# Two-layer trunk: gated delta rule, state-space scan, convolutional feed-forward, decode states

A Trainium2 kernel in Tile, and a series of changes to it. Each change is traced through the code, then its result is given.

`run` loads the activations and calls `gdn`, `ffn(0)`, `ssd` and `ffn(1)` over T = 520 columns, 512 of a sequence and 8 of decoding, with features on 128 partitions. `prep` streams weight tiles by DMA and splits each into a high copy on ScalarE and a remainder on VectorE or GpSimd. The sequence is handled in C = 4 chunks of 128 columns; `gdn_decays` and `ssd_group` build matrices of clamped exponential decays, which are multiplied into products from TensorE. Matmul results land in PSUM tiles from `psl` and `pss`, and VectorE or ScalarE evacuates them. Tile derives every semaphore from the tile accesses, and each tag hands out its slots in the order of the code's first writes.

## The inputs

The reference program's inputs, by name, type and shape:

~~~text
x_prompt: float32 [1, 512, 1024]
x_sample: float32 [8, 1, 1024]
cache_gdn_conv: float32 [1, 8, 3, 3072]
state_gdn: float32 [1, 8, 8, 128, 128]
cache_ssd_conv: float32 [1, 8, 3, 3072]
state_ssd: float32 [1, 8, 32, 64, 128]
cache_ffn_conv: float32 [2, 8, 2, 2816]
gdn_w_in: float32 [1, 1024, 4112]
gdn_conv_w: float32 [1, 4, 3072]
gdn_conv_b: float32 [1, 3072]
gdn_a_log: float32 [1, 8]
gdn_dt_bias: float32 [1, 8]
gdn_norm_w: float32 [1, 128]
gdn_w_out: float32 [1, 1024, 1024]
ssd_w_in: float32 [1, 1024, 5152]
ssd_conv_w: float32 [1, 4, 3072]
ssd_conv_b: float32 [1, 3072]
ssd_a_log: float32 [1, 32]
ssd_dt_bias: float32 [1, 32]
ssd_d: float32 [1, 32]
ssd_norm_w: float32 [1, 2048]
ssd_w_out: float32 [1, 2048, 1024]
ffn_w_up: float32 [2, 1024, 5632]
ffn_conv_w: float32 [2, 3, 2816]
ffn_conv_b: float32 [2, 2816]
ffn_w_down: float32 [2, 2816, 1024]
ln1_g: float32 [2, 1024]
ln1_b: float32 [2, 1024]
ln2_g: float32 [2, 1024]
ln2_b: float32 [2, 1024]
~~~

## The kernel

This version passes the check below. Parts that the changes do not touch are left out, as marked.

~~~python
from contextlib import ExitStack
import numpy as np
import concourse.bass as bass
import concourse.tile as tile
from concourse import mybir
from concourse._compat import with_exitstack
F32 = mybir.dt.float32
F32R = mybir.dt.float32r
I32 = mybir.dt.int32
AF = mybir.ActivationFunctionType
ALU = mybir.AluOpType
AX = mybir.AxisListType
PSUM = bass.MemoryType.PSUM
DRAM = bass.MemoryType.DRAM
P = 128
D = 1024
KD = D // P
S = 512
B = 8
T = S + B
HT = T // 2
C = 4
H = 8
DEPTH = 2
ND = 8
NN = 1
NA = 4
NB = 12
GF = 4
SF = 6
HU = 9
HS = 3
NU = 5
DS = 3
NS = 5
KB = 3
FF = 2816
KF = FF // P
SH = 32
G = 4
KI = 16
ALPHA = (2 * DEPTH) ** 0.25
LN_EPS = 1e-5
RMS_EPS = 1e-6
PC = {}
# ... lines 46 to 53 left out
NPC = _n
NROW = 8 + 8 + 32 + 32
SORD = []
# ... lines 57 to 61 left out
SCONV = [x for x in SORD if x[0] != "z"]
def _bc(ap, dims):
    return ap.to_broadcast(dims)
class Net:
    def __init__(self, ctx, tc, a):
        self.tc, self.nc, self.a, self.ctx = tc, tc.nc, a, ctx
        nc = self.nc
        pool = lambda name, bufs=1, **k: ctx.enter_context(tc.tile_pool(name=name, bufs=bufs, **k))
        self.const = pool("const")
        self.wp = pool("wp", 3)
        self.big = pool("big")
        self.up = pool("up", 5)
        self.keep = pool("keep")
        self.psl = pool("psl", 2, space=PSUM)
        self.pss = pool("pss", 1, space=PSUM)
        self.dram = pool("dram", 1, space=DRAM)
        self.spilled = set()
        self.later = []
# ... lines 80 to 82 left out
    def consts(self):
        nc, a, p = self.nc, self.a, self.const
        cn = p.tile([P, 7, P], F32, name="cn")
        nc.sync.dma_start(out=cn, in_=a["consts"])
        self.ident, self.U, self.ones, self.m16, self.bs16, self.bd16, self.last = (cn[:, i, :] for i in range(7))
        self.par = p.tile([P, NPC], F32, name="par")
        nc.sync.dma_start(out=self.par, in_=a["par"])
        self.halves = p.tile([P, 2, B], F32, name="halves")
        nc.vector.memset(self.halves[:, 0], -0.5)
        nc.vector.memset(self.halves[:, 1], 0.5)
        self.mean = p.tile([P, P], F32, name="mean")
        nc.vector.memset(self.mean, 1.0 / D)
    def pcol(self, name, i):
        o = PC[name][0] + i
        return self.par[:, o:o + 1]
    SA = {"kt", "vt", "qt", "kqk", "cb", "bt", "xtk", "sst", "tok", "gcum", "scum", "slast", "str"}
    SC = {"w", "st", "drms", "yd", "mean"}
    SD = {"dks", "vnt", "o", "ot", "yo", "var"}
    SY = {"w", "st"}
    SX = {"xt", "z", "xz", "z64", "x64", "u", "wt"}
    def unit_bank(self):
        self.nb += 1
        if not self.scan and self.nb % 3 == 1:
            return self.pss.tile([P, 512], F32, tag="X", name="psl", bufs=1)[:, :HT]
        return self.psl.tile([P, HT], F32, tag="l", name="psl")
    def sp(self, name):
        if not self.scan and name in self.SA:
            self.na += 1
            return self.pss.tile([P, 512], F32, tag="AY"[self.na % 2], name=name, bufs=1)
        tag = "Y" if self.scanodd and name in self.SY else "A" if name in self.SA else "C" if name in self.SC else "D" if name in self.SD else "X" if name in self.SX and self.odd else "Y" if self.scanodd and name in self.SY else "B"
        return self.pss.tile([P, 512], F32, tag=tag, name=name, bufs=1)
    def plan(self):
# ... lines 115 to 117 left out
        for h in range(H):
            for m in [3 * h, 3 * h + 1, 3 * h + 2] + ([24 + h - ND] if h >= ND else []):
                self._unit("gin", m, full, 8)
        for h in range(max(H - ND, 0), H):
            self._unit("gin", 24 + h, full, 8)
        self._parts("gout", NA, NA, KD, GF)
# ... lines 124 to 136 left out
        self.ready = {}
    def _unit(self, name, m, halves, nk, k0=0, chunk=None, tag=""):
        parts = []
        for k in range(k0, nk, 8):
            n = min(8, nk - k)
            if chunk is None:
                self.chunks.append(("w_" + name, m, k, n, len(self.units)))
                parts.append((len(self.chunks) - 1, 0, k, n))
            else:
                parts.append((len(self.chunks) - 1, chunk, k, n))
        self.units.append((name + tag, m, halves, parts))
    def _tail(self, name, nk, nsplit):
        for m in range(8 - nsplit):
            self._unit(name, m, (0, 1), nk)
        for h in (0, 1):
            for m in range(8 - nsplit, 8):
                self._unit(name, m, (h,), nk)
    def _parts(self, name, nm, ka, kb, nfull):
# ... lines 155 to 157 left out
        for h in (0, 1):
# ... lines 159 to 163 left out
            for m in range(nm):
                if m % per == 0:
                    self.chunks.append(("w_" + name + "b", m // per, 0, (kb - ka) * min(per, nm - m), len(self.units)))
                self._unit(name, m, (h,), kb, ka, chunk=(m % per) * (kb - ka), tag="b")
    def _up(self, l):
        n = f"up{l}"
        for m in range(HU):
            self._unit(n, m, (0,), 8)
        for m in range(5):
            self._unit(n, m, (1,), 8)
        for m in range(KF):
            if m > 0 and m + 4 < KF:
                self._unit(n, m + 4, (1,) if m + 4 < HU else (0, 1), 8)
            self._unit(n, KF + m, (0, 1), 8)
    def lo_pool(self, i):
        name, _, halves, _ = self.units[i]
        return name in ("gin", "sin") and len(halves) == 2 and (name == "gin" or i % 4 != 3)
    def prep(self):
        name, m, k0, kn, i = self.chunks[self.prepped]
        nc = self.nc
        mw = 64 if name in ("w_gba", "w_sdt") else P
        with self.tc.high_priority():
            raw = self.wp.tile([P, 8, P], F32, tag="raw", name="raw", bufs=2)
            nc.sync.dma_start(out=raw.rearrange("p k m -> p (k m)")[:, :kn * mw], in_=self.a[name][m][:, k0 * mw:(k0 + kn) * mw])
            raw = raw.rearrange("p k m -> p (k m)")[:, :kn * mw].rearrange("p (k m) -> p k m", m=mw)
            hi = self.wp.tile([P, 8, P], F32R, tag="hi", name="hi")
            lo = self.wp.tile([P, 8, P], F32R, tag="lo", name="lo")
            eng = nc.gpsimd if self.lo_pool(i) else nc.vector
            step = 8 if name in ("w_gin", "w_sin") else 4
            for k in range(0, kn, step):
                ks = slice(k, min(k + step, kn))
                nc.scalar.copy(out=hi[:, ks, :mw], in_=raw[:, ks, :])
                eng.tensor_tensor(out=lo[:, ks, :mw], in0=raw[:, ks, :], in1=hi[:, ks, :mw].bitcast(F32), op=ALU.subtract)
# ... lines 197 to 221 left out
    def next_name(self):
        return self.units[self.upos][0]
    def new_x(self):
        XH, XL = self.XH, self.XL
        self.src = lambda k: (XH[:, k, :], XL[:, k, :])
    def load_x(self):
        nc = self.nc
        self.prep()
        self.XH = self.big.tile([P, KD, T], F32R, name="XH")
        self.XL = self.big.tile([P, KD, T], F32R, name="XL")
        self.new_x()
        with self.tc.tile_pool(name="x0", bufs=8) as p:
            for k in range(KD):
                with self.tc.high_priority():
                    xt = p.tile([P, T], F32, tag="xf", name="xf")
# ... lines 237 to 239 left out
        self.xd = self.a["xT"]
    def split(self, xf, hi, lo, eng=None):
        nc = self.nc
        nc.scalar.copy(out=hi, in_=xf)
        (eng or nc.gpsimd).tensor_tensor(out=lo, in0=xf, in1=hi.bitcast(F32), op=ALU.subtract)
    def ln_begin(self, pool, R, idx):
        self.R = R
        self.lnp = pool
        self.lni = idx
        self.lnacc = self.lnp.tile([P, T], F32, tag="lnacc", name="lnacc", bufs=1)
        self.lnshift, self.lnsq = (pool.tile([P, T], F32, tag=n, name=n, bufs=1) for n in ("lnshift", "lnsq"))
        self.lnrows = ([], [])
        self.xd_new = None if idx != 1 else self.dram.tile([P, KD, T], F32, tag=f"xd{idx}", name="xd")
    def new_xr(self):
        if self.lni % 2:
            return self.lnp.tile([P, HT], F32, tag="xr", name="xr", bufs=4)
        return self.up.tile([P, 3 + T], F32, tag="u", name="xr")[:, :HT]
    def ln_add(self, xr, out, m, h, ps):
        self.nc.sync.dma_start(out=xr, in_=self.xd[:, m, h * HT:h * HT + HT])
        self.nc.vector.scalar_tensor_tensor(out=out, in0=xr, scalar=ALPHA, in1=ps, op0=ALU.mult, op1=ALU.add)
# ... lines 260 to 309 left out
    def ln_mean(self, name, *xs):
        ps = self.sp(name)[:, :HT]
        for i, x in enumerate(xs):
            self.nc.tensor.matmul(out=ps, lhsT=self.mean, rhs=x, start=i == 0, stop=i == len(xs) - 1)
        return ps
    def ln_square(self, row, hs, first):
        nc = self.nc
        acc = self.lnsq[:, hs]
        sq = acc if first else self.lnp.tile([P, HT], F32, tag="sq", name="sq", bufs=2)
        nc.scalar.activation(out=sq, in_=self.R[:, row, hs], func=AF.Square)
        if not first:
            nc.gpsimd.tensor_tensor(out=acc, in0=acc, in1=sq, op=ALU.add)
    def ln_half(self, h, row):
# ... lines 323 to 325 left out
        rstd = self.lnp.tile([P, HT], F32, tag="rstd", name="rstd", bufs=1)
        sq = self.lnp.tile([P, HT], F32, tag="sq", name="sq", bufs=2)
# ... lines 328 to 330 left out
        with self.tc.high_priority():
            nc.scalar.activation(out=rstd, in_=pm, func=AF.Square)
            pc = self.lnp.tile([P, HT], F32, tag="sq", name="pc", bufs=2)
# ... lines 334 to 365 left out
    def conv(self, u, y, w, wname, bname, i, pre):
        nc = self.nc
        nc.scalar.activation(out=y, in_=u[:, w - 1:w - 1 + T], func=AF.Identity,
                             bias=self.pcol(bname, i), scale=self.pcol(wname, i * w + w - 1))
        for j in range(w - 2, -1, -1):
            nc.vector.scalar_tensor_tensor(out=y[:, :S], in0=u[:, j:j + S], scalar=self.pcol(wname, i * w + j),
                                           in1=y[:, :S], op0=ALU.mult, op1=ALU.add)
        nc.vector.tensor_tensor(out=y[:, S:], in0=y[:, S:], in1=pre, op=ALU.add)
    def first_half(self, w, key, ps, keep):
        nc = self.nc
        if keep:
            u = self.new_u(w)
            nc.scalar.copy(out=u[:, w - 1:w - 1 + HT], in_=ps)
        else:
            t = self.up.tile([P, HT], F32, tag="uh", name="uh", bufs=2)
            nc.scalar.copy(out=t, in_=ps)
            u = self.dram.tile([P, HT], F32, tag="u%s%d" % key, name="ud")
            nc.sync.dma_start(out=u, in_=t)
        self.us[key] = u, keep
    def second_half(self, w, key, ps):
        nc = self.nc
        u, keep = self.us.pop(key)
        if not keep:
            d, u = u, self.new_u(w)
            nc.sync.dma_start(out=u[:, w - 1:w - 1 + HT], in_=d)
        nc.scalar.copy(out=u[:, w - 1 + HT:w - 1 + T], in_=ps)
        return u
    def new_u(self, w):
        u = self.up.tile([P, 3 + T], F32, tag="u", name="u")
        self.nc.gpsimd.memset(u[:, :w - 1], 0.0)
        return u
    def ffn(self, l):
        nc, tc, a = self.nc, self.tc, self.a
        W = 3
        with tc.tile_pool(name=f"ffn{l}", bufs=1) as fp:
            fh = fp.tile([P, KF, T], F32R, name="fh")
            fl = fp.tile([P, KF, T], F32R, name="fl")
            with tc.tile_pool(name=f"up{l}", bufs=1) as p:
                pre, cout = self.conv_setup(p, a["fcache"][:, l], KF, W, "fcw", l * KF)
                ss = {}
                def evac(name, m, h, ps):
                    hs = slice(h * HT, h * HT + HT)
                    if m < KF:
                        if h == 0:
                            self.first_half(W, (name, m), ps, m < NU or m >= HU)
                        else:
                            u = self.second_half(W, (name, m), ps)
                            s = p.tile([P, T], F32, tag="s", name="s", bufs=5)
                            self.conv(u, s, W, "fcw", "fcb", l * KF + m, pre[:, m, :])
                            nc.scalar.activation(out=s, in_=s, func=AF.Silu)
                            nc.gpsimd.tensor_copy(out=cout[:, m, :], in_=u[:, 2 + S - 2:2 + T])
                            ss[m] = s
                            if m > 4:
                                for _ in range(2):
# ... lines 420 to 422 left out
                    else:
                        m -= KF
                        f = p.tile([P, HT], F32, tag="f", name="f", bufs=3)
                        nc.vector.tensor_tensor(out=f, in0=ss[m][:, hs], in1=ps, op=ALU.mult)
                        self.split(f, fh[:, m, hs], fl[:, m, hs])
                while self.next_name() == f"up{l}":
# ... lines 429 to 432 left out
            with tc.tile_pool(name=f"lnf{l}", bufs=1) as lp:
                self.ln_begin(lp, lp.tile([P, KD, T], F32, name="R"), 2 * l + 1)
                while self.upos < len(self.units) and self.next_name() == f"down{l}":
                    self.unit(self.ln_evac)
    def conv_setup(self, p, cache_in, n, w, wname, w0):
        nc = self.nc
        pre = p.tile([P, n, B], F32, name="pre")
        cout = p.tile([P, n, w - 1 + B], F32, name="cout")
        with self.tc.tile_pool(name="cset", bufs=1) as q:
            cache = q.tile([P, n, w - 1, B], F32, name="cache")
# ... lines 443 to 445 left out
            tmp = q.tile([P, n, B], F32, name="pretmp")
# ... lines 447 to 451 left out
    def transpose(self, out, in_, n=P):
        self.nc.tensor.transpose(out=out, in_=in_, identity=self.ident[:n, :n])
    def softplus(self, pool, z, n, tag):
        nc = self.nc
        t = {k: pool.tile([P, n], F32, tag=tag + k, name=tag + k) for k in "ewqr"}
        e, w, q, r = (t[k] for k in "ewqr")
        nc.vector.scalar_tensor_tensor(out=w, in0=z, scalar=-1.0, in1=z, op0=ALU.mult, op1=ALU.min)
        nc.scalar.activation(out=e, in_=w, func=AF.Exp)
        nc.vector.tensor_scalar(out=w, in0=e, scalar1=2.0, scalar2=None, op0=ALU.add)
        nc.vector.reciprocal(out=w, in_=w)
# ... lines 462 to 467 left out
        nc.vector.tensor_tensor(out=r, in0=r, in1=w, op=ALU.mult)
        nc.vector.scalar_tensor_tensor(out=r, in0=z, scalar=0.0, in1=r, op0=ALU.max, op1=ALU.add)
        return r
    def power(self, x, y, which):
        n = x.shape[-1]
        self.nc.gpsimd.tensor_tensor(out=y, in0=x, in1=self.halves[:, which, :n], op=ALU.pow)
    def rsqrt(self, out, ps, eps):
        nc = self.nc
        nc.vector.tensor_scalar(out=out, in0=ps, scalar1=eps, scalar2=None, op0=ALU.add)
        nc.vector.reciprocal(out=out, in_=out)
        nc.scalar.activation(out=out, in_=out, func=AF.Sqrt)
    def tokens(self, pool, raw, name):
        nc = self.nc
        tk = pool.tile([P, C + 1, 64], F32, name=name)
        nc.vector.memset(tk[:, C, :], 0.0)
        ps = self.sp("tok")
        for c in range(C):
            self.transpose(ps[:, c * 64:c * 64 + 64], raw[:, c * P:(c + 1) * P], 64)
        self.transpose(ps[:B, C * 64:C * 64 + 64], raw[:, S:T], 64)
        nc.scalar.copy(out=tk[:, :C, :], in_=ps[:, :C * 64].rearrange("p (c f) -> p c f", f=64))
        nc.scalar.copy(out=tk[:B, C, :], in_=ps[:B, C * 64:C * 64 + 64])
        return tk
    def gdn(self):
        nc, tc, a = self.nc, self.tc, self.a
        W = 4
        with tc.tile_pool(name="gdnr", bufs=1) as rp:
            R = self.R = rp.tile([P, KD, T], F32, name="R")
            pre, cout = self.conv_setup(rp, a["gcache"], 24, W, "gcw", 0)
            self.Xi = rp.tile([P, C, 16], F32, name="Xi")
            nc.sync.dma_start(out=self.Xi, in_=a["xinit"])
            with tc.tile_pool(name="gates", bufs=1) as p:
                self.gdn_gates(rp, p)
            with tc.tile_pool(name="gdn", bufs=1) as p:
                self.Z = [p.tile([P, C, n], F32, name=f"Z{n}") for n in (P, 32)]
                nc.gpsimd.memset(self.Z[0], 0.0)
                us, st = {}, {}
                def evac(name, m, h, ps):
                    if m >= 24:
                        z = self.up.tile([P, HT], F32, tag="uh", name="z", bufs=2)
# ... lines 507 to 517 left out
                    if h == 1:
                        hd, j = divmod(m, 3)
                        if j == 0:
                            st["kq", hd] = p.tile([P, 2, T], F32, tag="kq", name="kq", bufs=3)
# ... lines 522 to 524 left out
                        else:
                            y = st["v", hd] = p.tile([P, T], F32, tag="v", name="v", bufs=2)
# ... lines 527 to 552 left out
                for h in range(H - NN, H):
                    self.gdn_norm(p, h, xs.pop(0))
                for h in range(max(H - ND, 0), H):
                    self.unit(evac)
                nc.sync.dma_start(out=a["o_gconv"], in_=cout)
                self.scan = False
                def first(name, m, h, ps):
                    r = R[:, m, h * HT:h * HT + HT]
                    xr = self.up.tile([P, HT], F32, tag="uh", name="xr", bufs=2)
                    nc.scalar.copy(out=r, in_=ps)
                    nc.sync.dma_start(out=xr, in_=self.xd[:, m, h * HT:h * HT + HT])
                    nc.vector.scalar_tensor_tensor(out=r, in0=xr, scalar=ALPHA, in1=r, op0=ALU.mult, op1=ALU.add)
# ... lines 565 to 571 left out
            with tc.tile_pool(name="lng", bufs=1) as lp:
# ... lines 573 to 575 left out
    def gate_rows(self, q):
        nc = self.nc
        rows = q.tile([P, NROW], F32, name="rows")
        nc.sync.dma_start(out=rows, in_=self.a["rows"].partition_broadcast(P))
        raw = self.up.tile([P, 3 + T], F32, tag="u", name="raw")[:64]
        return raw, rows
    def gdn_gates(self, p, q):
        nc = self.nc
        self.dec = p.tile([P, C, H], F32, name="gdec")
        self.egl = p.tile([P, C, H], F32, name="egl")
        self.beta = p.tile([P, C + 1, H], F32, name="beta")
        self.eg = p.tile([P, C, H], F32, name="eg")
        gc = p.tile([P, C * H], F32, name="gc")
        self.gcum = gc.rearrange("p (c h) -> p c h", h=H)
        self.ngc = p.tile([P, C, H], F32, name="ngc")
        self.dbeta = p.tile([P, H, B], F32, name="dbeta")
        self.deg = self.keep.tile([P, H, B], F32, tag="k1", name="deg")
        self.qd2 = p.tile([P, H, B], F32, name="qd2")
        self.ud = p.tile([P, H, B], F32, name="ud")
        self.kqv = p.tile([P, H, 3, B], F32, name="kqv")
        self.vn = self.keep.tile([P, H, B], F32, tag="k0", name="vn")
        raw, rows = self.gate_rows(q)
        def evac(name, m, h, ps):
            nc.scalar.copy(out=raw[:, h * HT:h * HT + HT], in_=ps[:64])
        self.unit(evac)
        self.gdn_gates2(q, raw, rows, gc)
    def gdn_gates2(self, p, raw, rows, gc):
        nc = self.nc
        tk = self.tokens(p, raw, "gtk")
        NB = (C + 1) * H
        beta = self.beta
        nc.scalar.activation(out=beta, in_=tk[:, :, 0:H], func=AF.Exp, scale=-1.0)
        nc.vector.tensor_scalar(out=beta, in0=beta, scalar1=1.0, scalar2=None, op0=ALU.add)
        nc.vector.reciprocal(out=beta, in_=beta)
        z = p.tile([P, C + 1, H], F32, name="gz")
        nc.vector.tensor_tensor(out=z, in0=tk[:, :, 32:32 + H], in1=_bc(rows[:, None, 0:H], [P, C + 1, H]), op=ALU.add)
        sp = self.softplus(p, z.rearrange("p c h -> p (c h)"), NB, "gsp").rearrange("p (c h) -> p c h", h=H)
        ea = p.tile([P, H], F32, name="gea")
        nc.scalar.activation(out=ea, in_=rows[:, H:2 * H], func=AF.Exp)
        g = p.tile([P, C + 1, H], F32, name="gg")
        nc.vector.scalar_tensor_tensor(out=g, in0=sp, scalar=-1.0, in1=_bc(ea[:, None, :], [P, C + 1, H]),
                                       op0=ALU.mult, op1=ALU.mult)
        ps = self.sp("gcum")
        nc.tensor.matmul(out=ps[:, :C * H], lhsT=self.U, rhs=g[:, :C, :].rearrange("p c h -> p (c h)"), start=True, stop=True)
        nc.vector.tensor_copy(out=gc, in_=ps[:, :C * H])
        nc.vector.tensor_scalar(out=self.ngc.rearrange("p c h -> p (c h)"), in0=gc, scalar1=-1.0, scalar2=None, op0=ALU.mult)
        self.transpose(ps[:C * H, P:2 * P], self.ngc.rearrange("p c h -> p (c h)"))
        gr = p.tile([C * H, P], F32, name="gr")
        nc.vector.tensor_copy(out=gr, in_=ps[:C * H, P:2 * P])
        self.gd = self.dram.tile([H, C, P], F32, name="gd")
        for c in range(C):
            nc.sync.dma_start(out=self.gd[:, c, :], in_=gr[c * H:(c + 1) * H, :])
        glast = p.tile([P, C, H], F32, name="glast")
        nc.tensor.matmul(out=ps[:, 2 * P:2 * P + C * H], lhsT=self.last, rhs=gc, start=True, stop=True)
        nc.vector.tensor_copy(out=glast.rearrange("p c h -> p (c h)"), in_=ps[:, 2 * P:2 * P + C * H])
        nc.vector.tensor_tensor(out=self.dec, in0=glast, in1=self.gcum, op=ALU.subtract)
        nc.scalar.activation(out=self.dec, in_=self.dec, func=AF.Exp)
        nc.scalar.activation(out=self.egl, in_=glast, func=AF.Exp)
        nc.scalar.activation(out=self.eg, in_=self.gcum, func=AF.Exp)
        dd = p.tile([B, 2, H], F32, name="gdd")
        nc.vector.tensor_copy(out=dd[:, 0, :], in_=beta[:B, C, :])
        nc.scalar.activation(out=dd[:, 1, :], in_=g[:B, C, :], func=AF.Exp)
        ddd = self.dram.tile([B, 2, H], F32, name="ddd")
        nc.sync.dma_start(out=ddd, in_=dd)
        db = p.tile([P, B, 2, H], F32, name="gdb")
# ... lines 641 to 643 left out
    def gdn_decays(self, p, h):
        nc = self.nc
        both = p.tile([P, 2, C, P], F32, tag="gbc", name="gbc", bufs=4)
        qe, gbc = both[:, 0], both[:, 1]
        nc.sync.dma_start(out=qe, in_=self.gd[h].rearrange("c t -> (c t)").partition_broadcast(P))
        for c in range(C):
            nc.vector.tensor_scalar(out=gbc[:, c, :], in0=qe[:, c, :], scalar1=self.gcum[:, c, h:h + 1], scalar2=0.0,
                                    op0=ALU.add, op1=ALU.max)
        nc.scalar.activation(out=both, in_=both, func=AF.Exp, scale=-1.0)
        return gbc, qe
    def gdn_head(self, p, h, kq, v, decays):
        nc = self.nc
        E, qe = decays
        M = p.tile([P, C, P], F32, tag="M", name="M", bufs=3)
        ps4 = lambda n: self.sp(n).rearrange("p (c k) -> p c k", k=P)
# ... lines 659 to 662 left out
        ss = p.tile([P, C], F32, tag="ss", name="ss", bufs=2)
        Kd = p.tile([P, C, P], F32, tag="Kd", name="Kd", bufs=4)
        for c in range(C):
            nc.scalar.activation(out=Kd[:, c, :], in_=kt[:, c, :], func=AF.Square, accum_out=ss[:, c:c + 1])
        for c in range(C):
            nc.scalar.mul(out=Kd[:, c, :], in_=kt[:, c, :], mul=self.dec[:, c, h:h + 1])
        nc.vector.tensor_scalar(out=ss, in0=ss, scalar1=1e-6, scalar2=None, op0=ALU.add)
        nb = p.tile([P, C], F32, tag="nb", name="nb", bufs=2)
        nc.vector.reciprocal(out=nb, in_=ss)
        bt = self.beta[:, :C, h]
        nc.vector.scalar_tensor_tensor(out=nb, in0=nb, scalar=-1.0, in1=bt, op0=ALU.mult, op1=ALU.mult)
        Kc = p.tile([P, C - 1, P], F32, tag="Kc", name="Kc", bufs=3)
        nc.vector.tensor_tensor(out=Kc, in0=kt[:, 1:, :], in1=_bc(self.eg[:, 1:, h:h + 1], [P, C - 1, P]), op=ALU.mult)
        for half in range(2):
            ps = self.sp("kqk").rearrange("p (c n) -> p c n", c=2)
            for j in range(2):
                c = 2 * half + j
                nc.tensor.matmul(out=ps[:, j, :], lhsT=kq[:, 0, cs(c)], rhs=kq[:, :, cs(c)], start=True, stop=True)
            hc = slice(2 * half, 2 * half + 2)
            nc.vector.tensor_tensor(out=M[:, hc, :], in0=E[:, hc, :], in1=ps[:, :, :P], op=ALU.mult)
            nc.vector.tensor_tensor(out=E[:, hc, :], in0=E[:, hc, :], in1=ps[:, :, P:], op=ALU.mult)
        nc.gpsimd.tensor_tensor(out=E, in0=E, in1=_bc(self.U[:, None, :], [P, C, P]), op=ALU.mult)
        Xe = p.tile([P, C, P], F32, tag="Xe", name="Xe", bufs=1)
        nc.gpsimd.tensor_tensor(out=Xe, in0=M, in1=_bc(self.bs16[:, None, :], [P, C, P]), op=ALU.mult)
        Ac = p.tile([P, C, 16], F32, tag="Ac", name="Ac", bufs=1)
# ... lines 688 to 690 left out
        Ad = self.dram.tile([8, 16, C, 16], F32, tag=f"Ad{h}", name="Ad")
        nc.sync.dma_start(out=Ad.rearrange("b i c j -> (b i) c j"), in_=Ac)
        Dt = p.tile([P, 1041], F32, tag="D", name="D", bufs=1)
        D = Dt[:, :1024].rearrange("p (i c j) -> p i c j", c=C, j=16)
# ... lines 695 to 697 left out
        rk = p.tile([P, C], F32, tag="rk", name="rk", bufs=2)
        self.power(ss, rk, 1)
        nc.gpsimd.tensor_scalar(out=rk, in0=rk, scalar1=-1.0, scalar2=None, op0=ALU.mult)
# ... lines 701 to 703 left out
        sq = p.tile([P, C], F32, tag="sq", name="sq", bufs=4)
# ... lines 705 to 709 left out
        Vc = p.tile([P, C, P], F32, tag="Vc", name="Vc", bufs=3)
        for c in range(C):
            nc.scalar.mul(out=Vc[:, c, :], in_=vt[:, c, :], mul=rk[:, c:c + 1])
        nc.gpsimd.tensor_tensor(out=qe, in0=kq[:, 1, :S].rearrange("p (c t) -> p c t", t=P), in1=qe, op=ALU.mult)
        X16 = p.tile([P, C, 16], F32, tag="X16", name="X16", bufs=2)
        nc.gpsimd.tensor_copy(out=X16, in_=self.Xi)
        tmp = p.tile([P, 2, C, 16], F32, tag="Xtmp", name="Xtmp", bufs=2)
        pairs = D.rearrange("p (a t) c j -> p a t c j", t=2)
        link = Dt[:, 1:1041].rearrange("p (a r) -> p a r", r=130)[:, :, :64].rearrange("p a (c j) -> p a c j", j=16)[:, :, :, 0]
        fill = p.tile([P, 8, C, 16], F32, tag="Xe", name="fill", bufs=1)
# ... lines 720 to 729 left out
        X = p.tile([P, C, P], F32, tag="X", name="X", bufs=2)
# ... lines 731 to 735 left out
        XT = p.tile([P, C, P], F32, tag="XT", name="XT", bufs=2)
        nc.scalar.copy(out=XT, in_=xp)
        Z = self.Z[0]
# ... lines 739 to 754 left out
        Z = self.Z[1]
        halves = [(slice(b, b + 32), slice(b + 32, b + 64)) for b in (0, 64)]
        ps = self.sp("z")[:, :C * 32].rearrange("p (c k) -> p c k", k=32)
        for q0, q1 in halves:
            for c in range(C):
                nc.tensor.matmul(out=ps[q1, c, :], lhsT=M[q0, c, q1], rhs=X[q0, c, q0], start=True, stop=True)
        for q0, q1 in halves:
            nc.vector.tensor_copy(out=Z[q1], in_=ps[q1])
        ps = self.sp("xz")[:, :2 * C * 32].rearrange("p (t c k) -> p t c k", t=2, k=32)
        for q0, q1 in halves:
            for c in range(C):
                nc.tensor.matmul(out=ps[q0, 1, c, :], lhsT=Z[q1, c, :], rhs=XT[q1, c, q1], start=True, stop=True)
        q0, q1 = halves[0]
        for c in range(C):
            nc.tensor.matmul(out=ps[q1, 0, c, :], lhsT=XT[q1, c, q1], rhs=Z[q1, c, :], start=True, stop=True)
        for q0, q1 in halves:
            nc.vector.tensor_copy(out=XT[q0, :, q1], in_=ps[q0, 1])
        q0, q1 = halves[0]
        nc.scalar.copy(out=X[q1, :, q0], in_=ps[q1, 0])
        ps = self.sp("z64")[:, :C * 64].rearrange("p (c k) -> p c k", k=64)
        for c in range(C):
            nc.tensor.matmul(out=ps[64:, c, :], lhsT=M[:64, c, 64:], rhs=X[:64, c, :64], start=True, stop=True)
        Z = p.tile([P, C, 64], F32, tag="Z64", name="Z64", bufs=1)
# ... lines 778 to 782 left out
        uo = p.tile([P, C, P], F32, tag="uo", name="uo", bufs=3)
# ... lines 784 to 787 left out
        WT = p.tile([P, C - 1, P], F32, tag="WT", name="WT", bufs=3)
# ... lines 789 to 793 left out
        su = p.tile([P, C], F32, tag="su", name="su", bufs=4)
        return dict(h=h, Kd=Kd, WT=WT, QK=E, qe=qe, uo=uo, su=su, sq=sq, S=None)
    def gdn_chunk(self, p, c, x):
        nc = self.nc
# ... lines 798 to 804 left out
        Sn = p.tile([P, P], F32, tag="Sn", name="Sn", bufs=3)
# ... lines 806 to 810 left out
        if c:
            nc.tensor.matmul(out=ps, lhsT=x["qe"][:, c, :], rhs=St, start=True, stop=False)
        nc.tensor.matmul(out=ps, lhsT=x["QK"][:, c, :], rhs=w, start=c == 0, stop=True)
        nc.scalar.copy(out=x["uo"][:, c, :], in_=ps)
# ... lines 815 to 818 left out
    def gdn_norm(self, p, h, x):
        nc = self.nc
        t = p.tile([P, C], F32, tag="nt", name="nt", bufs=2)
        f = p.tile([P, C], F32, tag="nf", name="nf", bufs=2)
        nc.vector.tensor_scalar(out=t, in0=x["sq"], scalar1=RMS_EPS * P, scalar2=RMS_EPS * P * 1e-6, op0=ALU.mult, op1=ALU.add)
        nc.vector.scalar_tensor_tensor(out=t, in0=x["su"], scalar=1.0 / P, in1=t, op0=ALU.mult, op1=ALU.add)
        self.power(t, f, 0)
# ... lines 826 to 832 left out
    def gdn_decode(self, p, h):
        nc = self.nc
        HB = B // 2
        kqv = self.kqv[:, h]
        k, q, vd = (kqv[:, t, :] for t in range(3))
        pr = p.tile([P, 2, B], F32, tag="pr", name="pr", bufs=2)
# ... lines 839 to 844 left out
        rows = p.tile([2 * B, P], F32, tag="vr", name="vr", bufs=2)
        nc.scalar.copy(out=rows, in_=ps[:2 * B, :P])
        dk = p.tile([P, 2, B], F32, tag="dk", name="dk", bufs=2)
        nc.vector.tensor_copy(out=dk, in_=ps[:, P:P + 2 * B].rearrange("p (t b) -> p t b", t=2))
        kr = self.dram.tile([2, B, P], F32, tag=f"kr{h}", name="kr")
        nc.sync.dma_start(out=kr.rearrange("t b d -> (t b) d"), in_=rows)
        ks = p.tile([P, 2, B], F32, tag="ks", name="ks", bufs=2)
        for i in range(2):
            bs = slice(i * HB, i * HB + HB)
            Sd = p.tile([P, HB, P], F32, tag="Sd", name="Sd", bufs=2)
            nc.sync.dma_start(out=Sd, in_=self.a["gstate"][:, h, bs])
            for t in range(2):
                m = p.tile([P, HB, P], F32, tag="kb", name="kb", bufs=KB)
# ... lines 858 to 861 left out
        sm = p.tile([P, 4, B], F32, tag="sm", name="sm", bufs=2)
        rk, t, _, t2 = (sm[:, i, :] for i in range(4))
        vn = self.vn[:, h, :]
        egh, bh = self.deg[:, h, :], self.dbeta[:, h, :]
        nc.vector.tensor_scalar(out=t, in0=ps2[:, 0, :], scalar1=1e-6, scalar2=None, op0=ALU.add)
        self.power(t, rk, 0)
        nc.vector.tensor_tensor(out=t, in0=rk, in1=egh, op=ALU.mult)
        nc.vector.tensor_tensor(out=t, in0=t, in1=ks[:, 0, :], op=ALU.mult)
        nc.vector.tensor_tensor(out=vn, in0=vd, in1=t, op=ALU.subtract)
        nc.vector.tensor_tensor(out=vn, in0=vn, in1=bh, op=ALU.mult)
        nc.vector.tensor_tensor(out=vn, in0=vn, in1=rk, op=ALU.mult)
        u = self.ud[:, h, :]
        nc.vector.tensor_tensor(out=t, in0=ks[:, 1, :], in1=egh, op=ALU.mult)
# ... lines 875 to 878 left out
    def gdn_state(self, p, after, h, i, kr):
        bs = slice(i * B // 2, (i + 1) * B // 2)
        self.state(p, after, self.a["gstate"][:, h, bs], kr[0, bs], self.deg[:, h, bs], self.vn[:, h, bs], self.a["o_gdec"][:, h, bs])
    def state(self, p, after, src, row, decay, col, dst):
        nc = self.nc
        D4 = [P, B // 2, P]
        St = p.tile(D4, F32, tag="Sd", name="Sd", bufs=2)
        nc.gpsimd.tensor_copy(out=St[:, 0, :1], in_=after)
        nc.sync.dma_start(out=St, in_=src)
        t = p.tile(D4, F32, tag="Sr", name="Sr", bufs=2)
# ... lines 889 to 894 left out
    def gdn_decode_norm(self, p, h0, h1):
# ... lines 896 to 898 left out
        t = p.tile([P, n, B], F32, name=f"dnt{h0}")
# ... lines 900 to 907 left out
    def ssd(self):
        nc, tc, a = self.nc, self.tc, self.a
        W = 4
        with tc.tile_pool(name="ssdr", bufs=1) as rp:
            new_y = lambda dt: rp.tile([P, T], dt, tag="y", name="y", bufs=KI + 1)
            Y = [new_y(F32) for _ in range(KI)]
            self.Y = lambda k: Y[k]
            pre, cout = self.conv_setup(rp, a["scache"], 24, W, "scw", 0)
            with tc.tile_pool(name="ssd", bufs=1) as p:
                nc.sync.dma_start(out=a["o_sold"], in_=a["sold"])
                raw = self.up.tile([P, 3 + T], F32, tag="u", name="raw")[:64]
                st = {}
                def evac(name, m, h, ps):
# ... lines 921 to 926 left out
                    if kind == "z":
                        if h == 0:
                            st["z", j] = p.tile([P, T], F32, tag="z", name="z", bufs=2)
# ... lines 930 to 938 left out
                    else:
# ... lines 940 to 942 left out
                        else:
                            y = st[kind] = p.tile([P, T], F32, tag=kind, name=kind, bufs=2)
# ... lines 945 to 953 left out
                early = [self.up.tile([P, 3 + T], F32R, tag="u", name="yh")[:, :T] for _ in range(2)]
# ... lines 955 to 957 left out
                self.xsum = self.dram.tile([P, KD, T], F32, name="xsum")
                def first(name, m, h, ps):
                    t = self.up.tile([P, 3 + T], F32, tag="u", name="xs")[:, :T]
                    xs = t[:, HT:]
                    self.ln_add(t[:, :HT], xs, m, h, ps)
                    nc.sync.dma_start(out=self.xsum[:, m, h * HT:h * HT + HT], in_=xs)
                    self.spilled.add((m, h))
# ... lines 965 to 970 left out
            with tc.tile_pool(name="lns", bufs=1) as lp:
                self.ln_begin(lp, lp.tile([P, KD, T], F32, name="lR"), 2)
# ... lines 973 to 975 left out
    def ssd_gates(self, pp, raw):
        nc = self.nc
        self.acum = pp.tile([P, C, SH], F32, name="acum")
        self.sdec = pp.tile([P, C, SH], F32, name="sdec")
        self.eal = pp.tile([P, C, SH], F32, name="eal")
        self.dt = pp.tile([P, C + 1, SH], F32, name="dt")
        self.ddt = self.keep.tile([P, B, 2, 16], F32, name="ddt")
        self.xdd = self.keep.tile([P, 16, B], F32, name="xdd")
        self.ad = self.dram.tile([SH, C, P], F32, name="ad")
        self.ade = self.dram.tile([SH, C, P], F32, name="ade")
        with self.tc.tile_pool(name="sgate", bufs=1) as p:
            rows = p.tile([P, NROW], F32, name="rows")
            nc.sync.dma_start(out=rows, in_=self.a["rows"].partition_broadcast(P))
            tk = self.tokens(p, raw, "stk")
            N = (C + 1) * SH
            z = p.tile([P, C + 1, SH], F32, name="sz")
# ... lines 992 to 994 left out
            ea = p.tile([P, SH], F32, name="sea")
            nc.scalar.activation(out=ea, in_=rows[:, 48:80], func=AF.Exp)
            da = p.tile([P, C + 1, SH], F32, name="sda")
            nc.vector.scalar_tensor_tensor(out=da, in0=self.dt, scalar=-1.0, in1=_bc(ea[:, None, :], [P, C + 1, SH]),
                                           op0=ALU.mult, op1=ALU.mult)
            ps = self.sp("scum")
            nc.tensor.matmul(out=ps[:, :P], lhsT=self.U, rhs=da[:, :C, :].rearrange("p c h -> p (c h)"), start=True, stop=True)
            ac = self.acum.rearrange("p c h -> p (c h)")
            nc.vector.tensor_copy(out=ac, in_=ps[:, :P])
            ps2 = self.sp("slast")
            nc.tensor.matmul(out=ps2[:, :P], lhsT=self.last, rhs=ac, start=True, stop=True)
            nc.scalar.activation(out=self.eal.rearrange("p c h -> p (c h)"), in_=ps2[:, :P], func=AF.Exp)
            sd = self.sdec.rearrange("p c h -> p (c h)")
            nc.vector.tensor_tensor(out=sd, in0=ps2[:, :P], in1=ac, op=ALU.subtract)
            nc.scalar.activation(out=sd, in_=sd, func=AF.Exp)
            eac = p.tile([P, P], F32, name="eac")
            nc.scalar.activation(out=eac, in_=ac, func=AF.Exp)
            for src, dst, nm in ((ac, self.ad, "a"), (eac, self.ade, "e")):
                ps3 = self.sp("str")
                self.transpose(ps3[:, :P], src)
                row = p.tile([P, P], F32, name="row" + nm)
# ... lines 1016 to 1018 left out
            dd = p.tile([B, 2, 2, 16], F32, name="sdd")
            nc.vector.tensor_copy(out=dd[:, :, 0, :], in_=self.dt[:B, C, :].rearrange("b (i s) -> b s i", s=2))
            nc.scalar.activation(out=dd[:, :, 1, :], in_=da[:B, C, :].rearrange("b (i s) -> b s i", s=2), func=AF.Exp)
            ddd = self.dram.tile([2, B, 2, 16], F32, name="sddd")
            for s in range(2):
                nc.sync.dma_start(out=ddd[s], in_=dd[:, s])
                nc.sync.dma_start(out=self.ddt[64 * s:64 * s + 64], in_=ddd[s].rearrange("b t i -> (b t i)").partition_broadcast(64))
    def ssd_group(self, p, g, Bt, Ct):
        nc, a = self.nc, self.a
        CB = p.tile([P, C, P], F32, tag="CB", name="CB", bufs=2)
        ps = self.sp("cb").rearrange("p (c k) -> p c k", k=P)
        for c in range(C):
            cs = slice(c * P, (c + 1) * P)
            nc.tensor.matmul(out=ps[:, c, :], lhsT=Bt[:, cs], rhs=Ct[:, cs], start=True, stop=True)
        nc.vector.tensor_tensor(out=CB, in0=ps, in1=_bc(self.U[:, None, :], [P, C, P]), op=ALU.mult)
        ps = self.sp("bt").rearrange("p (c k) -> p c k", k=P)
        for c in range(C):
            self.transpose(ps[:, c, :], Bt[:, c * P:(c + 1) * P])
        Bk = p.tile([P, C, P], F32, tag="Bk", name="Bk", bufs=1)
        nc.scalar.copy(out=Bk, in_=ps)
        hs = slice(8 * g, 8 * g + 8)
        xdt = p.tile([P, C, 8, 64], F32, tag="xdt", name="xdt", bufs=1)
# ... lines 1041 to 1049 left out
        for c in range(C):
            xd = p.tile([P, 8, 64], F32, tag="xd", name="xd", bufs=2)
# ... lines 1052 to 1054 left out
            Sn = p.tile([P, 8, 64], F32, tag="Sn", name="Sn", bufs=4)
# ... lines 1056 to 1063 left out
        for q in range(4):
# ... lines 1065 to 1067 left out
            for s in range(2):
                h = h0 + s
                E = p.tile([P, C, P], F32, tag="sE", name="sE", bufs=4)
                nc.sync.dma_start(out=E, in_=self.ad[h].rearrange("c t -> (c t)").partition_broadcast(P))
                for c in range(C):
                    nc.vector.tensor_scalar(out=E[:, c, :], in0=E[:, c, :], scalar1=self.acum[:, c, h:h + 1], scalar2=0.0,
                                            op0=ALU.subtract, op1=ALU.min)
                nc.scalar.activation(out=E, in_=E, func=AF.Exp)
                eng = nc.vector if s else nc.gpsimd
                eng.tensor_tensor(out=E, in0=E, in1=CB, op=ALU.mult)
# ... lines 1078 to 1084 left out
            ea = p.tile([P, S], F32, tag="ea", name="ea", bufs=2)
# ... lines 1086 to 1092 left out
    def ssd_bcast(self, p, g, Bt, Ct):
# ... lines 1094 to 1097 left out
        bc = p.tile([B, 2, P], F32, tag="bc", name="bc", bufs=2)
        nc.scalar.copy(out=bc, in_=ps[:B, :2 * P].rearrange("p (t n) -> p t n", t=2))
        t = p.tile([B, P + 1], F32, tag="bct", name="bct", bufs=2)
        nc.vector.tensor_tensor(out=t[:, :P], in0=bc[:, 0, :], in1=bc[:, 1, :], op=ALU.mult)
        nc.vector.tensor_reduce(out=t[:, P:], in_=t[:, :P], axis=AX.X, op=ALU.add)
        bd = self.dram.tile([2, B, P], F32, tag=f"bd{g}", name="bd")
        for i in range(2):
            nc.sync.dma_start(out=bd[i], in_=bc[:, i, :])
        cd = self.dram.tile([B, 1], F32, tag=f"cd{g}", name="cd")
        nc.sync.dma_start(out=cd, in_=t[:, P:])
        c = p.tile([P, B, P], F32, tag="cbc", name="cbc", bufs=2)
        nc.sync.dma_start(out=c, in_=bd[1].rearrange("b n -> (b n)").partition_broadcast(P))
        d = p.tile([P, B], F32, tag="bcd", name="bcd", bufs=2)
        nc.sync.dma_start(out=d, in_=cd.rearrange("b o -> (b o)").partition_broadcast(P))
        return c, d, bd
    def ssd_decode(self, p, g, q, x, bcs):
        nc, a = self.nc, self.a
        i = 4 * g + q
        HB = B // 2
# ... lines 1117 to 1119 left out
        y = p.tile([P, B], F32, tag="dy", name="dy", bufs=2)
        t = p.tile([P, B], F32, tag="dyt", name="dyt", bufs=2)
        for j in range(2):
            bs = slice(j * HB, j * HB + HB)
            Sd = p.tile([P, HB, P], F32, tag="Sd", name="Sd", bufs=3)
# ... lines 1125 to 1132 left out
    def ssd_state(self, p, after, i, j, bd):
        bs = slice(j * B // 2, (j + 1) * B // 2)
        self.state(p, after, self.a["sstate"][:, i, bs], bd[0][bs], self.ddt[:, bs, 1, i], self.xdd[:, i, bs], self.a["o_sdec"][:, i, bs])
    def ssd_norm(self, p, g):
        nc = self.nc
        sc = float((4 * P) ** -0.5)
        acc = p.tile([P, T], F32, tag="nacc", name="nacc", bufs=1)
        for j in range(4):
            y = self.Y(4 * g + j)
            if j == 0:
                nc.scalar.activation(out=acc, in_=y, func=AF.Square, scale=sc)
            else:
                sq = p.tile([P, T], F32, tag="nsq", name="nsq", bufs=2)
                nc.scalar.activation(out=sq, in_=y, func=AF.Square, scale=sc)
                nc.gpsimd.tensor_tensor(out=acc, in0=acc, in1=sq, op=ALU.add)
        f = p.tile([P, T], F32, tag="nf", name="nf", bufs=1)
# ... lines 1149 to 1156 left out
    def run(self):
        self.load_x()
        self.consts()
        self.gdn()
        self.ffn(0)
        self.ssd()
        self.ffn(1)
@with_exitstack
def trunk_kernel(ctx: ExitStack, tc: tile.TileContext, a: dict):
    Net(ctx, tc, a).run()
def _tiles(w, cols=P):
    k, m = w.shape
    return np.ascontiguousarray(w.reshape(k // P, P, m // cols, cols).transpose(2, 1, 0, 3)).reshape(m // cols, P, -1)
def _blocks(t, k0, k1):
    n = k1 - k0
    per = 8 // n
    r = (t.shape[0] + per - 1) // per
    o = np.zeros((r * per, P, n * P), t.dtype)
    o[:t.shape[0]] = t[:, :, k0 * P:k1 * P]
    return np.ascontiguousarray(o.reshape(r, per, P, n * P).transpose(0, 2, 1, 3)).reshape(r, P, -1)
def _feat(v, width=1):
    v = np.asarray(v)
    lead = v.shape[:-1]
    v = v.reshape(-1, v.shape[-1] // P, P).transpose(2, 1, 0)
    return np.ascontiguousarray(v).reshape((P, v.shape[1]) + lead)
def _gcols():
    order = []
    for h in range(H):
        order += [h, H + h, 2 * H + h]
    return order
def _scols():
    return [{"x": 4 * g + j, "B": KI + g, "C": KI + G + g}[k] for k, g, j in SCONV]
# ... lines 1189 to 1215 left out
    def put(name, v):
        s, w = PC[name]
        par[:, s:s + w] = v.reshape(P, w)
# ... lines 1219 to 1250 left out
OUTS = {
# ... lines 1252 to 1258 left out
    def conv(a, inv, w):
        if inv is not None:
            b = np.empty_like(a)
            b[:, inv] = a
            a = b
        return a.transpose(2, 1, 0).reshape(w - 1 + B, -1)
# ... lines 1265 to 1279 left out
def kernel(**inputs):
# ... lines 1281 to 1284 left out
    for n, v in arrays.items():
        aps[n] = nc.dram_tensor(n, v.shape, mybir.dt.from_np(v.dtype), kind="ExternalInput").ap()
    for n, shape in OUTS.items():
        aps[n] = nc.dram_tensor(n, shape, F32, kind="ExternalOutput").ap()
# ... lines 1289 to 1293 left out
~~~

## The check

Each version is built for the chip and then run in the instruction-level simulator with its race detector on. The run must end, and the outputs must be finite and agree with the reference within bounds. A version can fail by a data race (a PSUM bank conflict among them), a semaphore race, a deadlock, NaN or inf, wrong values, a read of memory that it has not written, or a refusal by the build. The simulator fills memory that was never written with NaN and refuses most reads of bytes that still belong to an earlier tile. Tile gives a tile its slot at its first write; tiles of one tag take their slots in the order in which the code first writes them, while other ready work may be reordered; a deadlock over slots is found when the kernel is built.

## Change 1, to the kernel above

This one passes the check and is taken as given; some later changes start from it.

~~~diff
--- before.py
+++ after.py
@@ -87,9 +87,6 @@
         self.ident, self.U, self.ones, self.m16, self.bs16, self.bd16, self.last = (cn[:, i, :] for i in range(7))
         self.par = p.tile([P, NPC], F32, name="par")
         nc.sync.dma_start(out=self.par, in_=a["par"])
-        self.halves = p.tile([P, 2, B], F32, name="halves")
-        nc.vector.memset(self.halves[:, 0], -0.5)
-        nc.vector.memset(self.halves[:, 1], 0.5)
         self.mean = p.tile([P, P], F32, name="mean")
         nc.vector.memset(self.mean, 1.0 / D)
     def pcol(self, name, i):
@@ -468,9 +465,15 @@
         nc.vector.tensor_tensor(out=r, in0=r, in1=w, op=ALU.mult)
         nc.vector.scalar_tensor_tensor(out=r, in0=z, scalar=0.0, in1=r, op0=ALU.max, op1=ALU.add)
         return r
-    def power(self, x, y, which):
-        n = x.shape[-1]
-        self.nc.gpsimd.tensor_tensor(out=y, in0=x, in1=self.halves[:, which, :n], op=ALU.pow)
+    def rsqrt_small(self, pool, x, y, n, tag):
+        nc = self.nc
+        t = pool.tile([P, n], F32, tag=tag, name=tag, bufs=2)
+        nc.vector.tensor_scalar(out=y.bitcast(I32), in0=x.bitcast(I32), scalar1=-0.5, scalar2=float(0x5F3759DF),
+                                op0=ALU.mult, op1=ALU.add)
+        for _ in range(3):
+            nc.vector.tensor_tensor(out=t, in0=x, in1=y, op=ALU.mult)
+            nc.vector.scalar_tensor_tensor(out=t, in0=t, scalar=-0.5, in1=y, op0=ALU.mult, op1=ALU.mult)
+            nc.vector.scalar_tensor_tensor(out=y, in0=t, scalar=1.5, in1=y, op0=ALU.add, op1=ALU.mult)
     def rsqrt(self, out, ps, eps):
         nc = self.nc
         nc.vector.tensor_scalar(out=out, in0=ps, scalar1=eps, scalar2=None, op0=ALU.add)
@@ -696,8 +699,8 @@
             nc.sync.dma_start(out=D[16 * b:16 * b + 16].rearrange("p i c j -> p (i c j)"),
                               in_=Ad[b].rearrange("i c j -> (i c j)").partition_broadcast(16))
         rk = p.tile([P, C], F32, tag="rk", name="rk", bufs=2)
-        self.power(ss, rk, 1)
-        nc.gpsimd.tensor_scalar(out=rk, in0=rk, scalar1=-1.0, scalar2=None, op0=ALU.mult)
+        self.rsqrt_small(p, ss, rk, C, "rst")
+        nc.vector.scalar_tensor_tensor(out=rk, in0=rk, scalar=-1.0, in1=ss, op0=ALU.mult, op1=ALU.mult)
         qt = ps4("qt")
         for c in range(C):
             self.transpose(qt[:, c, :], kq[:, 1, cs(c)])
@@ -822,7 +825,7 @@
         f = p.tile([P, C], F32, tag="nf", name="nf", bufs=2)
         nc.vector.tensor_scalar(out=t, in0=x["sq"], scalar1=RMS_EPS * P, scalar2=RMS_EPS * P * 1e-6, op0=ALU.mult, op1=ALU.add)
         nc.vector.scalar_tensor_tensor(out=t, in0=x["su"], scalar=1.0 / P, in1=t, op0=ALU.mult, op1=ALU.add)
-        self.power(t, f, 0)
+        self.rsqrt_small(p, t, f, C, "nst")
         uo = x["uo"]
         (nc.vector if h >= 6 else nc.gpsimd).tensor_tensor(out=uo, in0=uo, in1=_bc(f[:, :, None], [P, C, P]), op=ALU.mult)
         ps = self.sp("ot").rearrange("p (c k) -> p c k", k=P)
@@ -864,7 +867,7 @@
         vn = self.vn[:, h, :]
         egh, bh = self.deg[:, h, :], self.dbeta[:, h, :]
         nc.vector.tensor_scalar(out=t, in0=ps2[:, 0, :], scalar1=1e-6, scalar2=None, op0=ALU.add)
-        self.power(t, rk, 0)
+        self.rsqrt_small(p, t, rk, B, "rsd")
         nc.vector.tensor_tensor(out=t, in0=rk, in1=egh, op=ALU.mult)
         nc.vector.tensor_tensor(out=t, in0=t, in1=ks[:, 0, :], op=ALU.mult)
         nc.vector.tensor_tensor(out=vn, in0=vd, in1=t, op=ALU.subtract)
~~~

## Change 2, on top of change 1

~~~diff
--- before.py
+++ after.py
@@ -650,8 +650,7 @@
         qe, gbc = both[:, 0], both[:, 1]
         nc.sync.dma_start(out=qe, in_=self.gd[h].rearrange("c t -> (c t)").partition_broadcast(P))
         for c in range(C):
-            nc.vector.tensor_scalar(out=gbc[:, c, :], in0=qe[:, c, :], scalar1=self.gcum[:, c, h:h + 1], scalar2=0.0,
-                                    op0=ALU.add, op1=ALU.max)
+            nc.scalar.activation(out=gbc[:, c, :], in_=qe[:, c, :], func=AF.Relu, bias=self.gcum[:, c, h:h + 1])
         nc.scalar.activation(out=both, in_=both, func=AF.Exp, scale=-1.0)
         return gbc, qe
     def gdn_head(self, p, h, kq, v, decays):
@@ -682,8 +681,8 @@
                 c = 2 * half + j
                 nc.tensor.matmul(out=ps[:, j, :], lhsT=kq[:, 0, cs(c)], rhs=kq[:, :, cs(c)], start=True, stop=True)
             hc = slice(2 * half, 2 * half + 2)
-            nc.vector.tensor_tensor(out=M[:, hc, :], in0=E[:, hc, :], in1=ps[:, :, :P], op=ALU.mult)
-            nc.vector.tensor_tensor(out=E[:, hc, :], in0=E[:, hc, :], in1=ps[:, :, P:], op=ALU.mult)
+            nc.vector.scalar_tensor_tensor(out=M[:, hc, :], in0=E[:, hc, :], scalar=1.0, in1=ps[:, :, :P], op0=ALU.min, op1=ALU.mult)
+            nc.vector.scalar_tensor_tensor(out=E[:, hc, :], in0=E[:, hc, :], scalar=1.0, in1=ps[:, :, P:], op0=ALU.min, op1=ALU.mult)
         nc.gpsimd.tensor_tensor(out=E, in0=E, in1=_bc(self.U[:, None, :], [P, C, P]), op=ALU.mult)
         Xe = p.tile([P, C, P], F32, tag="Xe", name="Xe", bufs=1)
         nc.gpsimd.tensor_tensor(out=Xe, in0=M, in1=_bc(self.bs16[:, None, :], [P, C, P]), op=ALU.mult)
@@ -1073,11 +1072,9 @@
                 E = p.tile([P, C, P], F32, tag="sE", name="sE", bufs=4)
                 nc.sync.dma_start(out=E, in_=self.ad[h].rearrange("c t -> (c t)").partition_broadcast(P))
                 for c in range(C):
-                    nc.vector.tensor_scalar(out=E[:, c, :], in0=E[:, c, :], scalar1=self.acum[:, c, h:h + 1], scalar2=0.0,
-                                            op0=ALU.subtract, op1=ALU.min)
-                nc.scalar.activation(out=E, in_=E, func=AF.Exp)
-                eng = nc.vector if s else nc.gpsimd
-                eng.tensor_tensor(out=E, in0=E, in1=CB, op=ALU.mult)
+                    nc.scalar.activation(out=E[:, c, :], in_=E[:, c, :], func=AF.Relu, scale=-1.0, bias=self.acum[:, c, h:h + 1])
+                nc.scalar.activation(out=E, in_=E, func=AF.Exp, scale=-1.0)
+                nc.vector.tensor_tensor(out=E, in0=E, in1=CB, op=ALU.mult)
                 for c in range(C):
                     nc.tensor.matmul(out=yd[64 * s:64 * s + 64, c * P:(c + 1) * P], lhsT=xdt[:, c, 2 * q + s, :], rhs=E[:, c, :],
                                      start=True, stop=True)
~~~

The change moves the clamped decay differences in `gdn_decays` and `ssd_group` to ScalarE `Relu`, adds a minimum with 1.0 in `gdn_head`, and puts every `CB` product on VectorE. Two things are to be checked: whether the signs of `scale` and `bias` around `Relu` and `Exp` reproduce the former decays in `E`, and whether the `gbc` and `sE` slots are still released in an order that builds.

In `gdn_decays` the former pair added `self.gcum[:, c, h:h + 1]` and took the maximum with 0.0. The Trainium skill, "ScalarE: Activation LUTs", gives an activation as func of scale times input plus bias. With no scale passed, `Relu` yields max(qe + gcum, 0), the same value. In `ssd_group`, let a be the loaded row: the former decay was exp(min(a - acum, 0)). `scale=-1.0` with `bias=self.acum[:, c, h:h + 1]` makes max(acum - a, 0), and the `Exp` with `scale=-1.0` turns it into exp(min(a - acum, 0)) again. That argument is never positive, and the same holds for `gbc`, so, up to the rounding of `Exp`, the minimum with `scalar=1.0` returns `E` itself.

`both` has 4 slots under `gbc` and `E` has 4 under `sE`; each is first written by a `nc.sync.dma_start` that the diff leaves alone. Every replacement touches the same tiles as its predecessor. Tag order is fixed and ready work may pass blocked work, so changing the engine adds no condition to a release. The version it starts from builds, and no new edge closes a circle.

Verdict: it passes the check.

Result: the version passed the check.

## Change 3, on top of change 2

~~~diff
--- before.py
+++ after.py
@@ -681,8 +681,8 @@
                 c = 2 * half + j
                 nc.tensor.matmul(out=ps[:, j, :], lhsT=kq[:, 0, cs(c)], rhs=kq[:, :, cs(c)], start=True, stop=True)
             hc = slice(2 * half, 2 * half + 2)
-            nc.vector.scalar_tensor_tensor(out=M[:, hc, :], in0=E[:, hc, :], scalar=1.0, in1=ps[:, :, :P], op0=ALU.min, op1=ALU.mult)
-            nc.vector.scalar_tensor_tensor(out=E[:, hc, :], in0=E[:, hc, :], scalar=1.0, in1=ps[:, :, P:], op0=ALU.min, op1=ALU.mult)
+            nc.vector.tensor_tensor(out=M[:, hc, :], in0=E[:, hc, :], in1=ps[:, :, :P], op=ALU.mult)
+            nc.vector.tensor_tensor(out=E[:, hc, :], in0=E[:, hc, :], in1=ps[:, :, P:], op=ALU.mult)
         nc.gpsimd.tensor_tensor(out=E, in0=E, in1=_bc(self.U[:, None, :], [P, C, P]), op=ALU.mult)
         Xe = p.tile([P, C, P], F32, tag="Xe", name="Xe", bufs=1)
         nc.gpsimd.tensor_tensor(out=Xe, in0=M, in1=_bc(self.bs16[:, None, :], [P, C, P]), op=ALU.mult)
~~~

The change replaces the two `scalar_tensor_tensor` products in `gdn_head`, which cap `E` at 1.0, with plain `tensor_tensor` products. Two things are to be checked: whether the schedule built around the altered VectorE instructions still gives every tag its slots without deadlock, and whether `E` as left by `Relu` and `Exp` in `gdn_decays` is already finite and within the reference's bounds without the cap.

Each pass of `for half in range(2)` still makes two VectorE products: `M[:, hc, :]` from `E` and `ps`, then `E[:, hc, :]` in place from `E` and `ps`. Only an immediate and its `ALU.min` leave. The 3 slots of `M`, the 4 of `gbc` and the PSUM tile from `self.sp("kqk")` are therefore claimed at the same first writes and freed after the same accesses. Slots of one tag go out in code order, so the slot conditions equal those of the version it starts from, which builds. `ps` also remains the only PSUM input of each instruction.

`E` is the `gbc` half of `both`. `qe` holds negated cumulative gates of column t, because `gd` is filled from the transposed `self.ngc`; the bias is `gcum` of partition s. `Relu` leaves max(gcum_s - gcum_t, 0), which is never negative, and `Exp` with `scale=-1.0` then takes an argument of at most zero. Up to the rounding of `Exp`, `E` lies between 0 and 1 over the whole square, also where the mask `self.U` later removes it. A minimum with 1.0 returns such a value unchanged, so dropping it preserves both products.

Verdict: it passes the check.

Result: the version passed the check.

## Change 4, on top of change 2

~~~diff
--- before.py
+++ after.py
@@ -650,7 +650,8 @@
         qe, gbc = both[:, 0], both[:, 1]
         nc.sync.dma_start(out=qe, in_=self.gd[h].rearrange("c t -> (c t)").partition_broadcast(P))
         for c in range(C):
-            nc.scalar.activation(out=gbc[:, c, :], in_=qe[:, c, :], func=AF.Relu, bias=self.gcum[:, c, h:h + 1])
+            nc.vector.tensor_scalar(out=gbc[:, c, :], in0=qe[:, c, :], scalar1=self.gcum[:, c, h:h + 1], scalar2=0.0,
+                                    op0=ALU.add, op1=ALU.max)
         nc.scalar.activation(out=both, in_=both, func=AF.Exp, scale=-1.0)
         return gbc, qe
     def gdn_head(self, p, h, kq, v, decays):
@@ -681,8 +682,8 @@
                 c = 2 * half + j
                 nc.tensor.matmul(out=ps[:, j, :], lhsT=kq[:, 0, cs(c)], rhs=kq[:, :, cs(c)], start=True, stop=True)
             hc = slice(2 * half, 2 * half + 2)
-            nc.vector.scalar_tensor_tensor(out=M[:, hc, :], in0=E[:, hc, :], scalar=1.0, in1=ps[:, :, :P], op0=ALU.min, op1=ALU.mult)
-            nc.vector.scalar_tensor_tensor(out=E[:, hc, :], in0=E[:, hc, :], scalar=1.0, in1=ps[:, :, P:], op0=ALU.min, op1=ALU.mult)
+            nc.vector.tensor_tensor(out=M[:, hc, :], in0=E[:, hc, :], in1=ps[:, :, :P], op=ALU.mult)
+            nc.vector.tensor_tensor(out=E[:, hc, :], in0=E[:, hc, :], in1=ps[:, :, P:], op=ALU.mult)
         nc.gpsimd.tensor_tensor(out=E, in0=E, in1=_bc(self.U[:, None, :], [P, C, P]), op=ALU.mult)
         Xe = p.tile([P, C, P], F32, tag="Xe", name="Xe", bufs=1)
         nc.gpsimd.tensor_tensor(out=Xe, in0=M, in1=_bc(self.bs16[:, None, :], [P, C, P]), op=ALU.mult)
~~~

The change returns the `gbc` computation in `gdn_decays` to VectorE `tensor_scalar` and the `gdn_head` products to uncapped `tensor_tensor`, leaving `ssd_group` on ScalarE `Relu`. Two things are to be checked: whether the add and maximum bound `gbc` below by zero so that `E` needs no cap, and whether slot order stays free of deadlock with this division of work between VectorE and ScalarE.

For each of the 4 chunks, `op0=ALU.add` adds `self.gcum[:, c, h:h + 1]` to `qe[:, c, :]`, and `op1=ALU.max` with `scalar2=0.0` follows. `qe` comes from `gd`, the transpose of `self.ngc`, so the sum is gcum of the partition minus gcum of the column. Whatever its sign, the maximum leaves at least zero. `Exp` over `both` with `scale=-1.0` then sees at most zero in the `gbc` half, and `E` lies between 0 and 1 up to the rounding of `Exp`. There `min(E, 1.0)` is `E`, so the plain `tensor_tensor` products equal the capped ones.

`both` is first written by the DMA into `qe`, under a tag with 4 slots; `M` has 3, first written by the first product. The `tensor_scalar` reads `qe` and `gcum` and writes `gbc`, exactly the accesses of the activation it replaces, and the products keep `E`, `M` and `ps`. `Exp` on ScalarE reads all of `both`, so Tile makes it wait for the four VectorE writes. Ready work may pass blocked work on either engine, so each slot's release needs the same accesses as in the version it starts from, which builds.

Verdict: it passes the check.

Result: the version passed the check.

## Change 5, on top of change 1

~~~diff
--- before.py
+++ after.py
@@ -650,8 +650,7 @@
         qe, gbc = both[:, 0], both[:, 1]
         nc.sync.dma_start(out=qe, in_=self.gd[h].rearrange("c t -> (c t)").partition_broadcast(P))
         for c in range(C):
-            nc.vector.tensor_scalar(out=gbc[:, c, :], in0=qe[:, c, :], scalar1=self.gcum[:, c, h:h + 1], scalar2=0.0,
-                                    op0=ALU.add, op1=ALU.max)
+            nc.scalar.activation(out=gbc[:, c, :], in_=qe[:, c, :], func=AF.Relu, bias=self.gcum[:, c, h:h + 1])
         nc.scalar.activation(out=both, in_=both, func=AF.Exp, scale=-1.0)
         return gbc, qe
     def gdn_head(self, p, h, kq, v, decays):
~~~

The change computes `gbc` in `gdn_decays` with a ScalarE `Relu` activation biased by `gcum`, in place of a VectorE add and maximum. Two things are to be checked: whether `Relu` of `qe` plus the per-partition bias gives the values that the later `Exp` over `both` expects, and whether the added ScalarE work leaves a schedule in which every tile gets its slot.

`gdn_gates2` writes `gcum` and its negative `self.ngc`, and stores the transposed negative in `gd`. `gdn_decays` broadcasts `gd[h]` to all partitions, so `qe` at partition s and column t is -gcum_t, while the bias `self.gcum[:, c, h:h + 1]` is gcum_s. With no scale passed, `Relu` computes max(gcum_s - gcum_t, 0), which is what add followed by maximum with 0.0 computed. The output goes to `gbc` and `qe` is left intact. The single `Exp` with `scale=-1.0` over `both` thus receives a nonnegative `gbc`, giving decays of at most 1 up to rounding, and the unchanged `qe`, giving exp(gcum_t).

One call moves 4 instructions, one per chunk, from VectorE to ScalarE. Each reads `qe` and `gcum` and writes `gbc`, as its predecessor did. `both` keeps its tag, its `bufs=4` and its first write, the `nc.sync.dma_start` into `qe`; no tile is added and no reader moves past another first write. Since work that waits for a slot does not hold back ready work, the longer ScalarE stream may add time but adds no slot condition to those of the version it starts from, which builds.

Verdict: it passes the check.

Result: the version passed the check.
